# A change to a kernel

A Trainium2 kernel in raw Bass. Each change is traced through the code before it is run; then its result is given, and at the end why.

## The inputs

From the reference program:

~~~python
D_MODEL = 1024
BATCH = 1
SEQ = 2048
DEPTH = 1
POOL_WINDOWS = (2, 4, 8, 16)
POOL_GROUP = D_MODEL // 16
D_A = POOL_GROUP * len(POOL_WINDOWS)
N_HEADS = 8
HEAD_DIM = 64
D_B = N_HEADS * HEAD_DIM
Q_BLOCK = 128
SSM_GROUP = 16
D_C = D_MODEL // 4
SSM_GROUPS = D_C // SSM_GROUP
SSM_STATE = 64
DT_MIN = 0.001
DT_MAX = 0.1
DEEPNORM_ALPHA = (2.0 * DEPTH) ** 0.25
DEEPNORM_BETA = (8.0 * DEPTH) ** -0.25
LN_EPS = 1e-5
N_BRANCHES = 3
IN_SIZES = (D_A, D_A,
            D_B, D_B, D_B,
            N_HEADS,
            D_B,
            D_C, D_C,
            N_BRANCHES * D_MODEL)
IN_SPLITS = tuple(int(v) for v in np.cumsum(IN_SIZES)[:-1])
D_IN = int(sum(IN_SIZES))
F_OFFSET = D_A * 2 + D_B * 3
kernel_name = "hybrid_pool_fox_s5_gated_deepnorm"
~~~

The reference program's inputs, by name, type and shape:

~~~text
x: float32 [1, 2048, 1024]
w_in: float32 [1, 1024, 6152]
b_in: float32 [1, 6152]
pool_w: float32 [1, 4, 64, 64]
pool_scale: float32 [1, 256]
ssm_a_re: float32 [1, 16, 64]
ssm_a_im: float32 [1, 16, 64]
ssm_log_dt: float32 [1, 16]
ssm_b_re: float32 [1, 16, 64, 16]
ssm_b_im: float32 [1, 16, 64, 16]
ssm_c_re: float32 [1, 16, 16, 64]
ssm_c_im: float32 [1, 16, 16, 64]
ssm_d: float32 [1, 256]
w_glu: float32 [1, 256, 256]
b_glu: float32 [1, 256]
w_up_a: float32 [1, 256, 1024]
w_up_b: float32 [1, 512, 1024]
w_up_c: float32 [1, 256, 1024]
w_out: float32 [1, 1024, 1024]
ln_g: float32 [1, 1024]
ln_b: float32 [1, 1024]
~~~

## The kernel

This version passes the check below. Parts that the changes do not touch are left out, as marked.

~~~python
from contextlib import ExitStack
import numpy as np
import concourse.bass as bass
from concourse import mybir
F32 = mybir.dt.float32
F32R = mybir.dt.float32r
BF16 = mybir.dt.bfloat16
ACT = mybir.ActivationFunctionType
ALU = mybir.AluOpType
AX_X = mybir.AxisListType.X
P = 128
D = 1024
S = 2048
KT = D // P
HALF = S // 2
BANK = 512
NCH = HALF // BANK
WINDOWS = (2, 4, 8, 16)
HEADS = 8
HD = 64
D_B = HEADS * HD
D_C = D // 4
GROUPS, GC = 16, 16
TAU = 8
CHUNKS = HALF // TAU
ALPHA = 2.0 ** 0.25
EPS = 1e-5
T_ZC, T_ZA, T_SIL, T_QKV, T_GATE = 2, 2, 8, 12, 24
T_SIL0 = T_ZC + T_ZA
T_QKV0 = T_SIL0 + T_SIL
T_HALF = T_QKV0 + T_QKV
F_LOW = 32
TWO_PI = 6.283185307179586
# ... lines 34 to 46 stand in the diff
        def sem(name):
            return ctx.enter_context(nc.semaphore(name))
        wf_raw = sb("wf_raw", [P, KT, HEADS])
# ... lines 50 to 64 stand in the diff
        zs_y = zs_flat.rearrange("p (t c) -> p t c", t=TAU)
        glu_v = zs_flat.rearrange("p (e t) -> p e t", e=2)
# ... lines 67 to 73 stand in the diff
        kern = xw[0:GC, :, 0:P]
        fcum = m_in[0:HEADS].rearrange("p g c -> p (g c)")
        bx, by, cx, cy, bb, bw = (sb(n, [P, GROUPS, GC]) for n in ("bx", "by", "cx", "cy", "bb", "bw"))
        dT = sb("dT", [GC, GROUPS])
# ... lines 78 to 92 left out
        z_stored = [sem(f"z_stored{i}") for i in range(2)]
# ... lines 94 to 104 left out
        uses, at = {}, 0
        for hf in range(2):
            first = (("pool", 4), ("in_table", 4), ("kern", 4), ("v", 4))
# ... lines 108 to 244 left out
        def _(dve):
# ... lines 246 to 330 left out
            def state_inputs(hf):
# ... lines 332 to 335 left out
                for i in range(4):
                    ps = bank("v", hf, i)
                    src = ps[:].rearrange("p (g c) -> p g c", g=4)
# ... lines 339 to 629 left out
        def _(pool):
# ... lines 631 to 725 left out
            for hf in range(2):
# ... lines 727 to 741 left out
                for j in reversed(range(6)):
                    d = 1 << j
                    n = CHUNKS // (2 * d) - 1
                    combine(hf, j, slice(3 * d, 3 * d + 2 * d * (n - 1) + 1, 2 * d),
                            slice(2 * d, 2 * d + 2 * d * (n - 1) + 1, 2 * d), n)
# ... lines 747 to 754 stand in the diff
            pool.wait_ge(pool_stored, 64)
            pool.wait_ge(glu_stored, 64)
            pool.wait_ge(f_stored, 16)
def fill_plan():
# ... lines 759 to 770 left out
    ends, splits, done = {s: [] for s in slots}, {s: [] for s in slots}, 0
    splits["start"].append(1)
    for n, s in enumerate(slots):
        before, done = done, done + counts[s]
# ... lines 775 to 781 left out
Q_TILES = S // P
PHASE_HEADS = HEADS // 2
G_TILES = T_GATE // PHASE_HEADS
FILL_SHORT = (9, 6)
# ... lines 786 to 792 stand in the diff
            return ctx.enter_context(nc.sbuf_tensor(name, shape, dt))
        def sem(name):
            return ctx.enter_context(nc.semaphore(name))
# ... lines 796 to 807 stand in the diff
        row_sum = sb("row_sum", [P, Q_TILES])
# ... lines 809 to 817 left out
        gw_loaded = [sem(f"gw_loaded{i}") for i in range(2)]
        passed = [sem(f"passed{i}") for i in range(3)]
        g_stored = [sem(f"g_stored{i}") for i in range(NCH)]
# ... lines 821 to 840 stand in the diff
            w_rows = io["w_tiles"].rearrange("m p (k c) -> (m p) k c", c=P)
            def load_w(first_row, par):
                sp.dma_start(gw_raw[par][:], w_rows[bass.ds(first_row, P)]).then_inc(gw_loaded[par], 16)
            def store(row, now, m2, c):
                sp.wait_ge(g_ready, m2 + (NCH + 1))
# ... lines 846 to 852 left out
            for phase in range(2):
                now = (1 - phase) * HALF
                m0 = phase * T_GATE
                with sp.Fori(0, T_GATE // 2 - 1) as i:
                    for u in range(2):
                        for c in range(NCH):
                            store(i * (2 * P) + u * P, now, i * 4 + (m0 * 2 + 2 * u + c), c)
                        sp.wait_ge(g_done, i * 4 + (m0 * 2 + 2 * u + 2))
# ... lines 861 to 867 stand in the diff
                        if phase == 0 and u == 1:
                            sp.wait_ge(x_lo_used, NCH * T_GATE - NCH + c + 1)
                            for k in range(0, KT, 2):
                                rows = io["xT"][k * P:(k + 2) * P].rearrange("(k p) t -> p k t", p=P)
# ... lines 872 to 878 stand in the diff
                sp.wait_ge(g_stored[c], 16 * (2 * T_GATE + 1))
            sp.wait_ge(early_loaded, 16 * EARLY)
        @block.gpsimd
        def _(pool):
            def load_kq(q_row):
                for half in (slice(0, HD), slice(HD, P)):
                    pool.dma_start(k_ll[half].bitcast(F32), scr["qkvT"][bass.ds(q_row + D_B, HD)]).then_inc(kq_loaded, 16)
                    pool.dma_start(q_st[half].bitcast(F32), scr["qkvT"][bass.ds(q_row, HD)]).then_inc(kq_loaded, 16)
            def load_v(q_row):
                pool.dma_start(vT[:], scr["qkvT"][bass.ds(q_row + 2 * D_B, HD)]).then_inc(v_loaded, 16)
            def load_f(h):
                pool.dma_start(f_row[:], scr["fcum"][bass.ds(h, 1)].partition_broadcast(P)).then_inc(f_loaded, 16)
            def store_y(h8, row, p):
                pool.wait_ge(y_ready, h8 + (p + 1))
                pool.dma_start(scr["mixT"][bass.ds(row, HD), p * 2 * P:(p + 1) * 2 * P],
                               y_out[p % 2][:]).then_inc(y_stored, 16)
# ... lines 895 to 903 stand in the diff
                pool.wait_ge(s_full, h * S_PIECES + S_PIECES)
                load_kq(h * HD + HD)
                store_y(h * 8, h * HD + 2 * P, 6)
                load_v(h * HD + HD)
                pool.wait_ge(s_free, h * S_PIECES + S_PIECES)
# ... lines 909 to 930 stand in the diff
                    act.wait_ge(g_done, at(G_TILES * NCH, piece + 1))
                    act.wait_ge(g_stored[c], at(G_TILES * 16, 16 * (j + 1)))
                    act.sem_inc(passed[0])
                    act.activation(g_out[c][:], g_ps[c][:], ACT.Tanh, scale=0.5,
                                   bias=g_bias[:, bass.ds(in_phase(G_TILES, j), 1)]).then_inc(g_ready, 1)
            def low_rows(at, p):
                act.wait_ge(o_full, at(8, p + 1))
                act.activation(o_low[:], o_ps[HD:P, 0, :], ACT.Copy).then_inc(o_low_ready, 1)
            def split_kq(loaded):
                act.wait_ge(kq_loaded, loaded)
                act.activation(k_hh[:], k_ll[:].bitcast(F32), ACT.Copy).then_inc(k_hi, 1)
                act.activation(q_tmp[HD:P], q_st[HD:P].bitcast(F32), ACT.Copy, scale=HD ** -0.5).then_inc(q_hi_tmp, 1)
# ... lines 943 to 953 stand in the diff
                        for k in range(KT):
# ... lines 955 to 985 stand in the diff
            def split_w(at, j):
                dve.wait_ge(gw_split_hi, at(G_TILES, j + 1))
                dve.tensor_tensor(gw_lo[j % 2][:], gw_raw[j % 2][:], gw_hi[j % 2][:].bitcast(F32),
                                  ALU.subtract).then_inc(gw_split, 1)
# ... lines 990 to 1008 left out
            def split_kq(n):
                dve.wait_ge(k_hi, n)
                dve.tensor_tensor(k_ll[:], k_ll[:].bitcast(F32), k_hh[:].bitcast(F32),
                                  ALU.subtract).then_inc(k_lo, 1)
                dve.wait_ge(q_hi_tmp, n)
                dve.scalar_tensor_tensor(q_st[HD:P], q_st[HD:P].bitcast(F32), HD ** -0.5, q_tmp[HD:P].bitcast(F32),
                                         ALU.mult, ALU.subtract).then_inc(q_lo, 1)
            def before(phase):
# ... lines 1017 to 1019 left out
                else:
                    for c in range(NCH):
                        for k in range(KT):
                            cols = slice(c * BANK, (c + 1) * BANK)
# ... lines 1024 to 1043 stand in the diff
                    if t % 2 == 1:
                        dve.wait_ge(p_ready, at(Q_TILES, t + 1))
                        dve.reciprocal(row_inv[:, t - 1:t + 1], row_sum[:, t - 1:t + 1]).then_inc(inv_ready, 1)
                    for n, k0, keys in pieces(t):
                        dve.wait_ge(t_hi, at(PT_USES, n + 3))
# ... lines 1049 to 1059 stand in the diff
        def _(pe):
            def queries(at, t, part=slice(None)):
                for n, k0, keys in pieces(t)[part]:
                    if n >= 3:
                        pe.wait_ge(s_free, at(S_PIECES, n - 2))
# ... lines 1065 to 1082 left out
            def values(at, p):
# ... lines 1084 to 1093 left out
                pe.sem_inc(passed[2])
                for a in range(2):
# ... lines 1096 to 1106 stand in the diff
                            piece, r = divmod(filled[0], 3 * KT)
                            j, c = divmod(piece, NCH)
                            k, (w, x) = ((r, (gw_hi, x_lo)) if r < KT else
# ... lines 1110 to 1146 left out
                            values(at, t // 2 - 1)
                        turn(at, t, fill)
# ... lines 1149 to 1178 stand in the diff
        ln_g, ln_b = sb("ln_g", [P, D]), sb("ln_b", [P, D])
        stats = [sb(f"stats{m}", [P, 2, 6]) for m in range(2)]
# ... lines 1181 to 1183 left out
        u_ps = [ctx.enter_context(nc.psum_tensor(f"u_ps{i}", [P, 4, BLOCK], F32)) for i in range(2)]
        h_ps = [ctx.enter_context(nc.psum_tensor(f"h_ps{m}", [P, D], F32)) for m in range(2)]
# ... lines 1186 to 1198 stand in the diff
            body(0, True, False)
# ... lines 1200 to 1208 stand in the diff
            def load_mix(b):
                for g in range(YG):
                    for dst, src in ((mix[g], scr["mixT"]), (sil[g], scr["silT"])):
                        rows = src[g * (D // YG):(g + 1) * (D // YG)].rearrange("(k p) t -> p k t", p=P)
                        sp.dma_start(dst[:], rows[:, :, bass.ds(b * BLOCK, BLOCK)]).then_inc(mix_loaded[g], 16)
            gates = scr["gateT"].rearrange("(g d p) t -> d p g t", g=3, p=P)
            def load_gate(b, d):
                sp.dma_start(gate[d % RING][:], gates[d][:, :, bass.ds(b * BLOCK, BLOCK)]
                             ).then_inc(gate_loaded[d % RING], 16)
# ... lines 1218 to 1227 stand in the diff
                load_wu(i)
            def body(b, first, last):
                if not first and not last:
                    sp.wait_ge(y_split, b * YG + YG)
                    load_mix(b + 1)
                for d in range(KT):
                    sp.wait_ge(m_split, b * KT + (d + 1))
                    if d + RING < KT:
                        load_gate(b, d + RING)
                    elif not last:
                        load_gate(b + 1, d + RING - KT)
                    if first and d < KT // 2:
                        for k in range(2 * d, 2 * d + 2):
                            sp.dma_start(wo_raw[:, k, :], io["w_out"][:, k, :]).then_inc(wo_loaded[k // 2], 16)
                if first:
                    load_mix(1)
            blocks(sp, body)
        @block.scalar
        def _(act):
# ... lines 1247 to 1257 stand in the diff
            def root(b, m):
                act.wait_ge(h_var, b * 2 + (m + 1))
                act.activation(rstd[m][:], mean_var[m][:, 1:2], ACT.Sqrt).then_inc(h_root, 1)
            def body(b, first, last):
                for d in range(KT):
                    if first:
                        if d + EARLY < KT:
                            split_wu(d + EARLY)
                    elif d == 3:
                        root(b - 1, 1)
                    act.wait_ge(merged, b * KT + (d + 1))
                    act.activation(m_hi[:, d], gate[d % RING][:, 0], ACT.Copy, scale=0.5).then_inc(m_high, 1)
                    if first and d >= KT // 2:
# ... lines 1271 to 1297 stand in the diff
                                         ALU.subtract).then_inc(m_split, 1)
# ... lines 1299 to 1328 left out
            def body(b, first, last):
                if not first:
                    residual(b - 1, 1)
                for d in range(KT):
                    dve.wait_ge(lifted, b * KT + (d + 1))
                    dve.wait_ge(gate_loaded[d % RING], b * 32 + 16 * (d // RING + 1))
# ... lines 1335 to 1340 stand in the diff
                        normalise(b - 1, 1).then_inc(h_norm, 1)
                    g = gate[d % RING]
                    dve.wait_ge(weighted, b * KT + (d + 1))
                    dve.tensor_tensor(g[:, 0], g[:, 0], g[:, 1], ALU.add).then_inc(part_sum, 1)
                    if d:
                        split_m(b, d - 1)
                    dve.wait_ge(part_sum, b * KT + (d + 1))
# ... lines 1348 to 1362 stand in the diff
            done = BLOCKS * 8
            normalise(BLOCKS - 1, 1).then_inc(h_rstd, 1)
            dve.wait_ge(ln_loaded, 32)
# ... lines 1366 to 1370 left out
        def _(pe):
            def body(b, first, last):
                for d in range(KT):
                    if first:
                        pe.wait_ge(wu_split, d + 1)
                    if not first or d >= 2:
                        pe.wait_ge(weighted, b * KT + (d - 1))
                    for n, (k0, k1) in enumerate(BRANCH_K):
# ... lines 1379 to 1385 stand in the diff
                    mm.then_inc(lifted, 1)
                if not first:
                    pe.wait_ge(h_sum, b * 2)
                for m in range(2):
                    tok = slice(m * P, (m + 1) * P)
                    for k in range(KT):
# ... lines 1392 to 1398 stand in the diff
                                               w[:, k, c * BANK:(c + 1) * BANK], start=(k == 0 and j == 0),
# ... lines 1400 to 1403 left out
        def _(pool):
            def load_x(b, m):
                pool.dma_start(x_t[m][:], io["x_tok"][bass.ds(b * BLOCK + m * P, P)]).then_inc(xt_loaded[m], 16)
            def finish(b, m, last):
                pool.wait_ge(h_norm, b * 2 + (m + 1))
                if not (last and m == 1):
                    pool.tensor_tensor(x_t[m][:], x_t[m][:], ln_g[:], ALU.mult).then_inc(h_scaled, 1)
                    pool.wait_ge(h_scaled, b * 2 + (m + 1))
                    pool.tensor_tensor(x_t[m][:], x_t[m][:], ln_b[:], ALU.add).then_inc(h_out, 1)
                    pool.wait_ge(h_out, b * 2 + (m + 1))
                pool.dma_start(out[bass.ds(b * BLOCK + m * P, P)], x_t[m][:]).then_inc(out_stored[m], 16)
                pool.wait_ge(out_stored[m], b * 16 + 16)
                if not last:
                    load_x(b + 1, m)
# ... lines 1418 to 1431 stand in the diff
            pool.dma_start(ln_b[:], io["ln_b"].partition_broadcast(P)).then_inc(ln_loaded, 16)
            pool.wait_ge(ln_loaded, 32)
            blocks(pool, body)
def prelude(nc, ident, ident_b, mask):
    with nc.semaphore("made") as made, nc.Block() as block:
# ... lines 1437 to 1447 left out
SCRATCH = {"zcT": (D_C, S), "mixT": (D, S), "silT": (D, S), "qkvT": (3 * D_B, S), "gateT": (3 * D, S), "fcum": (HEADS, S)}
def hybrid_trunk(nc, io, out, stages=3):
    scr = {n: nc.dram_tensor(n, shape, F32, kind="Internal").ap() for n, shape in SCRATCH.items()}
    with ExitStack() as ctx:
        ident = ctx.enter_context(nc.sbuf_tensor("ident", [P, P], F32))
        mask = ctx.enter_context(nc.sbuf_tensor("mask", [P, P], BF16))
        ident_b = ctx.enter_context(nc.sbuf_tensor("ident_b", [P, P], BF16))
# ... lines 1455 to 1471 stand in the diff
    (za, ga, q, k, v, zf, gb, zc, gc, zg) = np.split(np.arange(cuts[-1]), cuts[:-1])
# ... lines 1473 to 1497 left out
def kernel(**inputs):
# ... lines 1499 to 1502 left out
    io = {n: nc.dram_tensor(f"in_{n}", a.shape, F32, kind="ExternalInput").ap() for n, a in arrays.items()}
# ... lines 1504 to 1507 left out
~~~

## The check

Each version is built for the chip and then run in the instruction-level simulator with its race detector on. The run must end, and the outputs must be finite and agree with the reference within bounds. A version can fail by a data race, a semaphore race, a deadlock, NaN or inf, wrong values, a read of memory that it has not written, or a refusal by the build. The simulator fills memory that was never written with NaN and refuses most reads of bytes that still belong to an earlier tile.

## Change 1, to the kernel above

~~~diff
--- before.py
+++ after.py
@@ -34,13 +34,45 @@
 PI_A = 6.28125
 PI_B = 0.0019350051879882812
 PI_C = TWO_PI - PI_A - PI_B
-EARLY = 3
+EARLY, EARLY_SPLIT = 3, 2
+BLOCK, YG = 2 * P, 4
+KEPT_BYTES = 4 * 2 * (16 + S // 2)
 ROUND = 1.5 * 2.0 ** 23
 def low_with_raw(nc, ctx, name, shape):
     low = ctx.enter_context(nc.sbuf_tensor(name, shape, F32R))
     raw = nc.alloc_sbuf_tensor_at(name + "_raw", shape, F32, offset=nc.sbuf_base - 4 * int(np.prod(shape[1:])))
     return low, raw
-def stage_project(nc, io, scr, ident, x_hi, x_lo, x_raw, w_hi, w_lo, w_raw):
+class Kept:
+    def __init__(self, nc, ctx, early_at):
+        homes = [nc.sbuf_base + i * KEPT_BYTES for i in range(4)]
+        ctx.enter_context(nc.sbuf_tensor("kept", [P, 4, KEPT_BYTES // 4], F32))
+        def at(name, home, shape, dt=F32, skip=0):
+            return nc.alloc_sbuf_tensor_at(name, shape, dt, offset=homes[home] + skip)
+        def sem(name):
+            return ctx.enter_context(nc.semaphore(name))
+        self.scratch = at("scratch", 0, [P, 2, HALF])
+        self.tmp = at("tmp", 1, [P, 2, 16 + HALF])
+        self.pool_u = [at(f"pool_u{i}", 2, [P, 16 + HALF], skip=i * 4 * (16 + HALF)) for i in range(2)]
+        self.xw = at("xw", 3, [P, GROUPS, CHUNKS + 1])
+        self.k_ll = at("k_ll", 0, [P, S], F32R)
+        self.q_st = at("q_st", 1, [P, S], F32R)
+        self.f_row = at("f_row", 2, [P, S])
+        self.vT = at("vT", 3, [HD, S])
+        self.q_tmp = at("q_tmp", 3, [P, S], F32R)
+        self.mix = [at(f"mix{g}", 0, [P, KT // YG, BLOCK], skip=g * 8 * P * (KT // YG)) for g in range(YG)]
+        self.sil = [at(f"sil{g}", 1, [P, KT // YG, BLOCK], skip=g * 8 * P * (KT // YG)) for g in range(YG)]
+        self.y_hi = at("y_hi", 2, [P, KT, BLOCK], F32R)
+        self.y_lo = at("y_lo", 3, [P, KT, BLOCK], F32R)
+        self.wu_at = early_at - 4 * KT * KT * P
+        self.wu_hi = nc.alloc_sbuf_tensor_at("wu_hi", [P, KT, KT, P], F32R, offset=self.wu_at)
+        self.early_raw = nc.alloc_sbuf_tensor_at("early_raw", [P, EARLY, KT, P], F32, offset=early_at)
+        self.early_lo = [nc.alloc_sbuf_tensor_at(f"wu_lo{i}", [P, KT, P], F32R, offset=early_at + i * KT * P * 4)
+                         for i in range(EARLY)]
+        self.kq_loaded, self.v_loaded, self.row_loaded = sem("kq_loaded"), sem("v_loaded"), sem("row_loaded")
+        self.mix_loaded = [sem(f"mix_loaded{g}") for g in range(YG)]
+        self.prod, self.y_high, self.y_split = sem("prod"), sem("y_high"), sem("y_split")
+        self.wu_high, self.wu_split = sem("wu_high"), sem("wu_split")
+def stage_project(nc, io, scr, kept, ident, x_hi, x_lo, x_raw, w_hi, w_lo, w_raw):
     with ExitStack() as ctx:
         def sb(name, shape, dt=F32):
             return ctx.enter_context(nc.sbuf_tensor(name, shape, dt))
@@ -50,15 +82,15 @@
         wf_st = sb("wf_st", [P, KT, P], F32R)
         f_bias = sb("f_bias", [HEADS, 1])
         bias = sb("bias", [P, T_HALF])
-        scratch = sb("scratch", [P, 2, HALF])
+        scratch = kept.scratch
         sig = sb("sig", [P, HALF])
         zout = [sb(f"zout{i}", [P, HALF]) for i in range(2)]
-        pool_u = [sb(f"pool_u{i}", [P, 16 + HALF]) for i in range(2)]
+        pool_u = kept.pool_u
         carry = sb("carry", [P, 2, 16])
         pool_w = sb("pool_w", [P, 2, P])
         pool_s = sb("pool_s", [P, 2])
         pool_edge = sb("pool_edge", [P, 2, 16])
-        tmp = sb("tmp", [P, 2, 16 + HALF])
+        tmp = kept.tmp
         pool_a, pool_b = tmp[:, 0, :], tmp[:, 1, :]
         zs = sb("zs", [P, 2, HALF])
         zs_flat = zs[:].rearrange("p j n -> p (j n)")
@@ -67,7 +99,7 @@
         u_sb = sb("u_sb", [P, GROUPS, CHUNKS])
         yT = u_sb[:].rearrange("p g c -> p (g c)").rearrange("p (j t) -> p j t", j=2)
         xs = sb("xs", [P, GROUPS, CHUNKS + 1])
-        xw = sb("xw", [P, GROUPS, CHUNKS + 1])
+        xw = kept.xw
         m_in = sb("m_in", [P, GROUPS, P])
         m_out = sb("m_out", [P, GROUPS, TAU + 1, GC])
         toep = sb("toep", [P, GROUPS, P])
@@ -747,8 +779,18 @@
                 pool.nop().then_inc(scanned, 1)
                 if hf == 1:
                     store_pooled(now, 1)
+                    stored = 8 * (T_SIL + T_QKV) + 8 * T_SIL
+                    pool.wait_ge(z_stored[0], stored + 16 * (D_B // P // 2) + 16)
+                    for half in (slice(0, HD), slice(HD, P)):
+                        pool.dma_start(kept.k_ll[half].bitcast(F32), scr["qkvT"][D_B:D_B + HD]).then_inc(kept.kq_loaded, 16)
+                        pool.dma_start(kept.q_st[half].bitcast(F32), scr["qkvT"][0:HD]).then_inc(kept.kq_loaded, 16)
+                    pool.wait_ge(z_stored[0], stored + 16 * (2 * D_B // P // 2) + 16)
+                    pool.dma_start(kept.vT[:], scr["qkvT"][2 * D_B:2 * D_B + HD]).then_inc(kept.v_loaded, 16)
                     pool.wait_ge(f_done, 1)
                     pool.dma_start(scr["fcum"], fcum).then_inc(f_stored, 16)
+                    pool.wait_ge(f_stored, 16)
+                    pool.wait_ge(pool_stored, 64)
+                    pool.dma_start(kept.f_row[:], scr["fcum"][0:1].partition_broadcast(P)).then_inc(kept.row_loaded, 16)
                 for e in range(2):
                     pool.wait_ge(glu_out, 2 * hf + e + 1)
                     store_mix(D_C + D_B + e * P, now, glu_v[:, e, :], glu_stored)
@@ -786,7 +828,7 @@
 FILL_START, FILL_END, FILL_TAIL, FILL_BETWEEN = 30, 16, 22, 3
 S_PIECES = sum(-(-(t + 1) // 4) for t in range(Q_TILES))
 PT_USES = 2 + S_PIECES
-def stage_attend(nc, io, scr, ident, ident_b, mask, x_hi, x_lo, x_raw, gw_hi, gw_lo, gw_raw, early_raw, early_at):
+def stage_attend(nc, io, scr, kept, ident, ident_b, mask, x_hi, x_lo, x_raw, gw_hi, gw_lo, gw_raw):
     fill_counts, fill_ends, w_splits = fill_plan()
     with ExitStack() as ctx:
         def sb(name, shape, dt=F32):
@@ -796,12 +838,8 @@
         g_bias = sb("g_bias", [P, T_GATE])
         g_out = [sb(f"g_out{i}", [P, BANK]) for i in range(NCH)]
         k_hh = sb("k_hh", [P, S], F32R)
-        k_ll = sb("k_ll", [P, S], F32R)
-        q_st = sb("q_st", [P, S], F32R)
-        q_tmp = sb("q_tmp", [P, S], F32R)
-        vT = sb("vT", [HD, S])
+        k_ll, q_st, q_tmp, vT, f_row = kept.k_ll, kept.q_st, kept.q_tmp, kept.vT, kept.f_row
         v_st = sb("v_st", [P, Q_TILES, 2 * HD], F32R)
-        f_row = sb("f_row", [P, S])
         s_sb = [sb(f"s_sb{i}", [P, S]) for i in range(2)]
         mx = [sb(f"mx{i}", [P, 4]) for i in range(2)]
         neg_max = [sb(f"neg_max{i}", [P, 1]) for i in range(2)]
@@ -821,20 +859,22 @@
         y_stored, y_free = sem("y_stored"), sem("y_free")
         x2_loaded = [[sem(f"x2_loaded{c}_{k}") for k in range(0, KT, 2)] for c in range(NCH)]
         x_lo_used, early_loaded = sem("x_lo_used"), sem("early_loaded")
-        (x2_hi, x2_split, gb_loaded, gb_half, gw_split_hi, gw_split, g_done, g_ready, kq_loaded, v_loaded, f_loaded, k_hi,
+        (x2_hi, x2_split, gb_loaded, gb_half, gw_split_hi, gw_split, g_done, g_ready, k_hi,
          k_lo, q_hi_tmp, q_hi, q_lo, s_full, s_free, max_ready, p_ready, t_full, t_hi, t_lo, inv_ready, o_full,
          o_low_ready, o_sum, y_ready) = (
             sem(n) for n in (
-                "x2_hi", "x2_split", "gb_loaded", "gb_half", "gw_split_hi", "gw_split", "g_done", "g_ready", "kq_loaded",
-                "v_loaded", "f_loaded", "k_hi", "k_lo", "q_hi_tmp", "q_hi", "q_lo", "s_full", "s_free", "max_ready",
+                "x2_hi", "x2_split", "gb_loaded", "gb_half", "gw_split_hi", "gw_split", "g_done", "g_ready", "k_hi", "k_lo", "q_hi_tmp", "q_hi", "q_lo", "s_full", "s_free", "max_ready",
                 "p_ready", "t_full", "t_hi", "t_lo", "inv_ready", "o_full", "o_low_ready", "o_sum", "y_ready"))
+        kq_loaded, v_loaded, f_loaded = kept.kq_loaded, kept.v_loaded, kept.row_loaded
         def pieces(t):
             n0 = sum(-(-(a + 1) // 4) for a in range(t))
             keys = (t + 1) * P
             return [(n0 + j, j * BANK, min(BANK, keys - j * BANK)) for j in range(-(-keys // BANK))]
+        def splits(slot, last):
+            return [j for j in w_splits[slot] if not (last and j == G_TILES)]
         def pieces_to(t):
             return pieces(t)[-1][0] + 1
-        assert nc.sbuf_base <= early_at
+        assert nc.sbuf_base <= kept.wu_at + 4 * (KT - EARLY_SPLIT) * KT * P
         block = ctx.enter_context(nc.Block())
         @block.sync
         def _(sp):
@@ -861,7 +901,7 @@
                         load_w(i * (2 * P) + (T_HALF + u + 2) * P, u)
                 if phase == 1:
                     for i in range(EARLY):
-                        sp.dma_start(early_raw[:, i].rearrange("p k c -> p (k c)"), io["w_up"][i]
+                        sp.dma_start(kept.early_raw[:, i].rearrange("p k c -> p (k c)"), io["w_up"][i]
                                      ).then_inc(early_loaded, 16)
                 for u in range(2):
                     for c in range(NCH):
@@ -872,7 +912,14 @@
                                 sp.dma_start(x_raw[:, k:k + 2, c * BANK:(c + 1) * BANK],
                                              rows[:, :, c * BANK:(c + 1) * BANK]).then_inc(x2_loaded[c][k // 2], 16)
                         store((T_GATE - 2 + u) * P, now, (m0 + T_GATE - 2 + u) * 2 + c, c)
-                    if phase == 0 or u == 0:
+                    if phase == 1 and u == 0:
+                        sp.wait_ge(s_full, HEADS * S_PIECES)
+                        sp.wait_ge(y_stored, 16 * (HEADS * 8 - 7))
+                        for g in range(YG):
+                            for dst, src in ((kept.mix[g], scr["mixT"]), (kept.sil[g], scr["silT"])):
+                                rows = src[g * (D // YG):(g + 1) * (D // YG)].rearrange("(k p) t -> p k t", p=P)
+                                sp.dma_start(dst[:], rows[:, :, 0:BLOCK]).then_inc(kept.mix_loaded[g], 16)
+                    if phase == 0:
                         sp.wait_ge(g_done, (m0 + T_GATE - 1 + u) * 2)
                         load_w((T_HALF + u) * P, u)
             for c in range(NCH):
@@ -895,9 +942,6 @@
                 pool.wait_ge(y_stored, h8 * 16 + 16 * (p + 1))
                 pool.sem_inc(y_free, 1)
             pool.sem_inc(y_free, 2)
-            load_kq(0)
-            load_v(0)
-            load_f(0)
             with pool.Fori(0, HEADS - 1) as h:
                 for p in range(6):
                     store_y(h * 8, h * HD + 2 * P, p)
@@ -909,22 +953,20 @@
                 load_f(h + 1)
                 store_y(h * 8, h * HD + 2 * P, 7)
             for p in range(8):
-                if p == 6:
-                    pool.wait_ge(s_full, HEADS * S_PIECES)
-                    load_kq(HEADS * HD)
                 store_y((HEADS - 1) * 8, (HEADS - 1) * HD + 2 * P, p)
         def phases(eng, before, body):
             for phase in range(2):
                 before(phase)
-                with eng.Fori(0, PHASE_HEADS) as i:
-                    body(lambda k, c: i * k + (c + phase * PHASE_HEADS * k), lambda k, c: i * k + c)
+                with eng.Fori(0, PHASE_HEADS - phase) as i:
+                    body(lambda k, c: i * k + (c + phase * PHASE_HEADS * k), lambda k, c: i * k + c, False)
+            body(lambda k, c: (HEADS - 1) * k + c, lambda k, c: (PHASE_HEADS - 1) * k + c, True)
         @block.scalar
         def _(act):
             def split_w(at, j):
                 act.wait_ge(gw_loaded[j % 2], at(G_TILES * 8, 16 * (j // 2 + 1)))
                 act.activation(gw_hi[j % 2][:], gw_raw[j % 2][:], ACT.Copy).then_inc(gw_split_hi, 1)
-            def gates(at, in_phase, slot):
-                for j in w_splits[slot]:
+            def gates(at, in_phase, slot, last=False):
+                for j in splits(slot, last):
                     split_w(at, j)
                 for piece in fill_ends[slot]:
                     j, c = divmod(piece, NCH)
@@ -943,11 +985,11 @@
                 act.activation(q_st[0:HD], q_st[0:HD].bitcast(F32), ACT.Copy, scale=HD ** -0.5).then_inc(q_hi, 1)
             def before(phase):
                 if phase == 0:
+                    split_kq(64)
+                    act.sem_inc(gw_split_hi, 1)
                     act.wait_ge(gb_loaded, 16)
                     act.activation(g_bias[:], g_bias[:], ACT.Copy, scale=0.5).then_inc(gb_half, 1)
                     act.wait_ge(gb_half, 1)
-                    act.sem_inc(gw_split_hi, 1)
-                    split_kq(64)
                 else:
                     act.wait_ge(g_done, NCH * T_GATE)
                     for c in range(NCH):
@@ -955,31 +997,39 @@
                             cols = slice(c * BANK, (c + 1) * BANK)
                             act.wait_ge(x2_loaded[c][k // 2], 16)
                             act.activation(x_hi[:, k, cols], x_raw[:, k, cols], ACT.Copy).then_inc(x2_hi, 1)
-            def body(at, in_phase):
+            def body(at, in_phase, last):
                 for b in range(2):
                     act.wait_ge(t_full, at(PT_USES, b + 1))
                     act.activation(v_st[:, 8 * b:8 * b + 8, 0:HD], t_ps[b][:].rearrange("p (t d) -> p t d", t=8),
                                    ACT.Copy).then_inc(t_hi, 1)
-                gates(at, in_phase, "start")
+                gates(at, in_phase, "start", last)
                 for t in range(Q_TILES):
                     act.wait_ge(max_ready, at(Q_TILES, t + 1))
                     row = s_sb[t % 2][:, 0:(t + 1) * P]
                     act.activation(row, row, ACT.Exp, bias=neg_max[t % 2][:],
                                    accum_out=row_sum[:, t:t + 1]).then_inc(p_ready, 1)
-                    gates(at, in_phase, (t, 0))
+                    gates(at, in_phase, (t, 0), last)
                     if t % 2 == 0 and t >= 2:
                         low_rows(at, t // 2 - 1)
                     for j, (n, k0, keys) in enumerate(pieces(t)):
                         if j:
-                            gates(at, in_phase, (t, j))
+                            gates(at, in_phase, (t, j), last)
                         act.wait_ge(t_full, at(PT_USES, n + 3))
                         act.activation(pt_hi[:, k0 // P:(k0 + keys) // P, (t % 2) * P:(t % 2 + 1) * P],
                                        t_ps[n % 2][:, 0:keys].rearrange("p (k q) -> p k q", q=P),
                                        ACT.Copy).then_inc(t_hi, 1)
-                gates(at, in_phase, "end")
-                split_kq(at(64, 128))
+                gates(at, in_phase, "end", last)
+                if last:
+                    act.wait_ge(early_loaded, 16 * EARLY)
+                    for i in range(EARLY_SPLIT):
+                        act.activation(kept.wu_hi[:, KT - 1 - i], kept.early_raw[:, i], ACT.Copy).then_inc(kept.wu_high, 1)
+                    for g in range(YG):
+                        act.wait_ge(kept.prod, g + 1)
+                        act.activation(group(kept.y_hi, g), kept.mix[g][:], ACT.Copy).then_inc(kept.y_high, 1)
+                else:
+                    split_kq(at(64, 128))
                 low_rows(at, 7)
-                gates(at, in_phase, "tail")
+                gates(at, in_phase, "tail", last)
             phases(act, before, body)
         @block.vector
         def _(dve):
@@ -1024,20 +1074,20 @@
                             dve.wait_ge(x2_hi, c * KT + k + 1)
                             dve.tensor_tensor(x_lo[:, k, cols], x_raw[:, k, cols], x_hi[:, k, cols].bitcast(F32),
                                               ALU.subtract).then_inc(x2_split, 1)
-            def body(at, in_phase):
+            def body(at, in_phase, last):
                 for b in range(2):
                     dve.wait_ge(t_hi, at(PT_USES, b + 1))
                     v8 = v_st[:, 8 * b:8 * b + 8, :]
                     dve.tensor_tensor(v8[:, :, HD:], t_ps[b][:].rearrange("p (t d) -> p t d", t=8),
                                       v8[:, :, 0:HD].bitcast(F32), ALU.subtract).then_inc(t_lo, 1)
-                for j in w_splits["start"]:
+                for j in splits("start", last):
                     split_w(at, j)
                 dve.wait_ge(f_loaded, at(16, 16))
                 logits(at, 0)
                 for t in range(Q_TILES):
                     if t + 1 < Q_TILES:
                         logits(at, t + 1)
-                    for j in w_splits[t, 0]:
+                    for j in splits((t, 0), last):
                         split_w(at, j)
                     if t % 2 == 0 and t >= 2:
                         output(at, t // 2 - 1)
@@ -1049,11 +1099,18 @@
                         part = (slice(None), slice(k0 // P, (k0 + keys) // P), slice((t % 2) * P, (t % 2 + 1) * P))
                         dve.tensor_tensor(pt_lo[part], t_ps[n % 2][:, 0:keys].rearrange("p (k q) -> p k q", q=P),
                                           pt_hi[part].bitcast(F32), ALU.subtract).then_inc(t_lo, 1)
-                for j in w_splits["end"]:
+                for j in splits("end", last):
                     split_w(at, j)
-                split_kq(at(1, 2))
+                if last:
+                    for i in range(EARLY_SPLIT):
+                        dve.wait_ge(kept.wu_high, i + 1)
+                        dve.tensor_tensor(kept.early_lo[i][:], kept.early_raw[:, i],
+                                          kept.wu_hi[:, KT - 1 - i].bitcast(F32), ALU.subtract).then_inc(kept.wu_split, 1)
+                    split_y(dve, kept, 0)
+                else:
+                    split_kq(at(1, 2))
                 output(at, 7)
-                for j in w_splits["tail"]:
+                for j in splits("tail", last):
                     split_w(at, j)
             phases(dve, before, body)
         @block.tensor
@@ -1096,11 +1153,7 @@
                     last = pe.transpose(o_ps[0:HD, 1, a * P:(a + 1) * P],
                                         row_inv[:, 2 * p + a:2 * p + a + 1].broadcast_to([P, HD]), ident[:])
                 last.then_inc(o_full, 1)
-            pe.sem_inc(g_ready, NCH)
-            for phase in range(2):
-                with pe.Fori(0, PHASE_HEADS) as i:
-                    def at(k, c):
-                        return i * k + (c + phase * PHASE_HEADS * k)
+            def head(at, phase):
                     filled = [0]
                     def fill(slot):
                         for _ in range(fill_counts[slot]):
@@ -1149,30 +1202,41 @@
                     fill("end")
                     values(at, 7)
                     fill("tail")
-BLOCK = 2 * P
+            pe.sem_inc(g_ready, NCH)
+            for phase in range(2):
+                with pe.Fori(0, PHASE_HEADS - phase) as i:
+                    head(lambda k, c: i * k + (c + phase * PHASE_HEADS * k), phase)
+            head(lambda k, c: (HEADS - 1) * k + c, 1)
 BLOCKS = S // BLOCK
 RING = 4
-WO_POOL = 5
-YG = 4
 BRANCH_K = ((0, 2), (2, 6), (6, 8))
-def stage_merge(nc, io, scr, out, early_raw, early_at):
+def group(t, g):
+    return t[:, g * (KT // YG):(g + 1) * (KT // YG)]
+def split_y(dve, kept, b):
+    def finish(g):
+        dve.wait_ge(kept.y_high, b * YG + (g + 1))
+        dve.tensor_tensor(group(kept.y_lo, g), kept.mix[g][:], group(kept.y_hi, g).bitcast(F32),
+                          ALU.subtract).then_inc(kept.y_split, 1)
+    for g in range(YG):
+        dve.wait_ge(kept.mix_loaded[g], b * 32 + 32)
+        dve.tensor_tensor(kept.mix[g][:], kept.mix[g][:], kept.sil[g][:], ALU.mult).then_inc(kept.prod, 1)
+        if g:
+            finish(g - 1)
+    finish(YG - 1)
+def stage_merge(nc, io, scr, kept, out):
     with ExitStack() as ctx:
         def sb(name, shape, dt=F32):
             return ctx.enter_context(nc.sbuf_tensor(name, shape, dt))
         def sem(name):
             return ctx.enter_context(nc.semaphore(name))
-        wu_hi, wo_hi = sb("wu_hi", [P, KT, KT, P], F32R), sb("wo_hi", [P, KT, D], F32R)
-        wu_lo = [nc.alloc_sbuf_tensor_at(f"wu_lo{i}", [P, KT, P], F32R, offset=early_at + i * KT * P * 4)
-                 for i in range(EARLY)]
-        wu_raw = [early_raw[:, i] for i in range(EARLY)]
+        wu_hi, wo_hi = kept.wu_hi, sb("wo_hi", [P, KT, D], F32R)
+        wu_lo, wu_raw = list(kept.early_lo), [kept.early_raw[:, i] for i in range(EARLY)]
         for i in range(EARLY, KT):
             low, raw = low_with_raw(nc, ctx, f"wu_lo{i}", [P, KT, P])
             wu_lo.append(low)
             wu_raw.append(raw[:])
         wo_lo, wo_raw = low_with_raw(nc, ctx, "wo_lo", [P, KT, D])
-        mix = [sb(f"mix{g}", [P, KT // YG, BLOCK]) for g in range(YG)]
-        sil = [sb(f"sil{g}", [P, KT // YG, BLOCK]) for g in range(YG)]
-        y_hi, y_lo = sb("y_hi", [P, KT, BLOCK], F32R), sb("y_lo", [P, KT, BLOCK], F32R)
+        mix, sil, y_hi, y_lo = kept.mix, kept.sil, kept.y_hi, kept.y_lo
         m_hi, m_lo = sb("m_hi", [P, KT, BLOCK], F32R), sb("m_lo", [P, KT, BLOCK], F32R)
         gate = [sb(f"gate{i}", [P, 3, BLOCK]) for i in range(RING)]
         x_t = [sb(f"x_t{m}", [P, D]) for m in range(2)]
@@ -1186,13 +1250,14 @@
         wu_loaded = [sem(f"wu_loaded{i}") for i in range(EARLY, KT)]
         wo_loaded = [sem(f"wo_loaded{i}") for i in range(KT // 2)]
         gate_loaded = [sem(f"gate_loaded{i}") for i in range(RING)]
-        mix_loaded = [sem(f"mix_loaded{g}") for g in range(YG)]
+        mix_loaded, prod, y_high, y_split = kept.mix_loaded, kept.prod, kept.y_high, kept.y_split
+        wu_high, wu_split = kept.wu_high, kept.wu_split
         xt_loaded = [sem(f"xt_loaded{m}") for m in range(2)]
         out_stored = [sem(f"out_stored{m}") for m in range(2)]
-        (ln_loaded, passed, wu_high, wu_split, wo_high, wo_split, wo_split_v, prod, y_high, y_split, lifted, weighted, part_sum, merged,
+        (ln_loaded, passed, wo_high, wo_split, lifted, weighted, part_sum, merged,
          m_high, m_split, h_full, h_sum, h_stats, h_mean, h_var, h_root, h_rstd, h_norm, h_scaled, h_out) = (
             sem(n) for n in (
-                "ln_loaded", "passed", "wu_high", "wu_split", "wo_high", "wo_split", "wo_split_v", "prod", "y_high", "y_split", "lifted",
+                "ln_loaded", "passed", "wo_high", "wo_split", "lifted",
                 "weighted", "part_sum", "merged", "m_high", "m_split", "h_full", "h_sum", "h_stats", "h_mean",
                 "h_var", "h_root", "h_rstd", "h_norm", "h_scaled", "h_out"))
         def blocks(eng, body):
@@ -1200,9 +1265,7 @@
             with eng.Fori(1, BLOCKS - 1) as b:
                 body(b, False, False)
             body(BLOCKS - 1, False, True)
-        def group(t, g):
-            return t[:, g * (KT // YG):(g + 1) * (KT // YG)]
-        assert nc.sbuf_base <= early_at
+        assert nc.sbuf_base <= kept.wu_at
         block = ctx.enter_context(nc.Block())
         @block.sync
         def _(sp):
@@ -1218,10 +1281,9 @@
             def load_wu(i):
                 sp.dma_start(wu_raw[i].rearrange("p k c -> p (k c)"), io["w_up"][i]
                              ).then_inc(wu_loaded[i - EARLY], 16)
-            load_mix(0)
             load_gate(0, 0)
+            load_wu(EARLY)
             load_gate(0, 1)
-            load_wu(EARLY)
             for d in range(2, RING):
                 load_gate(0, d)
             for i in range(EARLY + 1, KT):
@@ -1247,11 +1309,11 @@
             def split_wu(i):
                 if i >= EARLY:
                     act.wait_ge(wu_loaded[i - EARLY], 16)
-                act.activation(wu_hi[:, i], wu_raw[i], ACT.Copy).then_inc(wu_high, 1)
+                act.activation(wu_hi[:, KT - 1 - i], wu_raw[i], ACT.Copy).then_inc(wu_high, 1)
             def split_wo(k):
                 act.wait_ge(wo_loaded[k // 2], 32)
                 act.activation(wo_hi[:, k], wo_raw[:, k], ACT.Copy).then_inc(wo_high, 1)
-            def split_y(b):
+            def high_y(b):
                 for g in range(YG):
                     act.wait_ge(prod, b * YG + (g + 1))
                     act.activation(group(y_hi, g), mix[g][:], ACT.Copy).then_inc(y_high, 1)
@@ -1271,27 +1333,19 @@
                         for k in range(2 * d - KT, 2 * d - KT + 2):
                             split_wo(k)
                 if not last:
-                    split_y(b + 1)
+                    high_y(b + 1)
                 root(b, 0)
-            for i in range(EARLY):
+            for i in range(EARLY_SPLIT, EARLY):
                 split_wu(i)
-            split_y(0)
             blocks(act, body)
             root(BLOCKS - 1, 1)
         @block.vector
         def _(dve):
             def low(dst, src, hi, done):
                 dve.tensor_tensor(dst, src, hi.bitcast(F32), ALU.subtract).then_inc(done, 1)
-            def split_y(b):
-                def finish(g):
-                    dve.wait_ge(y_high, b * YG + (g + 1))
-                    low(group(y_lo, g), mix[g][:], group(y_hi, g), y_split)
-                for g in range(YG):
-                    dve.wait_ge(mix_loaded[g], b * 32 + 32)
-                    dve.tensor_tensor(mix[g][:], mix[g][:], sil[g][:], ALU.mult).then_inc(prod, 1)
-                    if g:
-                        finish(g - 1)
-                finish(YG - 1)
+            def low_wu(i):
+                dve.wait_ge(wu_high, i + 1)
+                low(wu_lo[i][:], wu_raw[i], wu_hi[:, KT - 1 - i], wu_split)
             def split_m(b, d):
                 dve.wait_ge(m_high, b * KT + (d + 1))
                 dve.scalar_tensor_tensor(m_lo[:, d], gate[d % RING][:, 0], 0.5, m_hi[:, d].bitcast(F32), ALU.mult,
@@ -1335,6 +1389,8 @@
                     flat = gate[d % RING][:].rearrange("p g t -> p (g t)")
                     dve.scalar_tensor_tensor(flat, flat, 1.0, u_ps[d % 2][:, 0:3].rearrange("p g t -> p (g t)"),
                                              ALU.add, ALU.mult).then_inc(weighted, 1)
+                    if first and d + EARLY < KT:
+                        low_wu(d + EARLY)
                     if not first and d == 3:
                         moments(b - 1, 1)
                     if not first and d == 5:
@@ -1348,15 +1404,16 @@
                     dve.tensor_tensor(g[:, 0], g[:, 0], g[:, 2], ALU.add).then_inc(merged, 1)
                 split_m(b, KT - 1)
                 if first:
-                    for k in range(WO_POOL, KT):
+                    for k in range(KT):
                         dve.wait_ge(wo_high, k + 1)
-                        low(wo_lo[:, k], wo_raw[:, k], wo_hi[:, k], wo_split_v)
+                        low(wo_lo[:, k], wo_raw[:, k], wo_hi[:, k], wo_split)
                 if not last:
-                    split_y(b + 1)
+                    split_y(dve, kept, b + 1)
                 residual(b, 0)
                 moments(b, 0)
                 normalise(b, 0).then_inc(h_norm, 1)
-            split_y(0)
+            for i in range(EARLY_SPLIT, EARLY):
+                low_wu(i)
             blocks(dve, body)
             residual(BLOCKS - 1, 1)
             moments(BLOCKS - 1, 1)
@@ -1379,7 +1436,7 @@
                         for k in range(k0, k1):
                             if d == 0 and k % (KT // YG) == 0:
                                 pe.wait_ge(y_split, b * YG + (k // (KT // YG) + 1))
-                            hi, lo = wu_hi[:, d, k, :], wu_lo[d][:, k, :]
+                            hi, lo = wu_hi[:, KT - 1 - d, k, :], wu_lo[d][:, k, :]
                             for j, (w, y) in enumerate(((hi, y_hi), (lo, y_hi), (hi, y_lo))):
                                 mm = pe.matmul(u_ps[d % 2][:, n, :], w, y[:, k, :],
                                                start=(k == k0 and j == 0), stop=(k == k1 - 1 and j == 2))
@@ -1392,7 +1449,7 @@
                         if m == 0:
                             pe.wait_ge(m_split, b * KT + (k + 1))
                             if first:
-                                pe.wait_ge(*((wo_split, k + 1) if k < WO_POOL else (wo_split_v, k + 1 - WO_POOL)))
+                                pe.wait_ge(wo_split, k + 1)
                         for j, (y, w) in enumerate(((m_hi, wo_hi), (m_hi, wo_lo), (m_lo, wo_hi))):
                             for c in range(2):
                                 mm = pe.matmul(h_ps[m][:, c * BANK:(c + 1) * BANK], y[:, k, tok],
@@ -1418,14 +1475,6 @@
             def body(b, first, last):
                 for m in range(2):
                     finish(b, m, last)
-            for i in range(KT):
-                pool.wait_ge(wu_high, i + 1)
-                pool.tensor_tensor(wu_lo[i][:], wu_raw[i], wu_hi[:, i].bitcast(F32),
-                                   ALU.subtract).then_inc(wu_split, 1)
-            for k in range(WO_POOL):
-                pool.wait_ge(wo_high, k + 1)
-                pool.tensor_tensor(wo_lo[:, k], wo_raw[:, k], wo_hi[:, k].bitcast(F32),
-                                   ALU.subtract).then_inc(wo_split, 1)
             for m in range(2):
                 load_x(0, m)
             pool.dma_start(ln_g[:], io["ln_g"].partition_broadcast(P)).then_inc(ln_loaded, 16)
@@ -1455,17 +1504,17 @@
         prelude(nc, ident, ident_b, mask)
         top = nc.sbuf_base + nc.sbuf_bytes_remaining
         early_at = top - EARLY * KT * P * 4
-        early_raw = nc.alloc_sbuf_tensor_at("early_raw", [P, EARLY, KT, P], F32, offset=early_at)
+        kept = Kept(nc, ctx, early_at)
         with ExitStack() as x_ctx:
             x_hi = x_ctx.enter_context(nc.sbuf_tensor("x_hi", [P, KT, HALF], F32R))
             x_lo, x_raw = low_with_raw(nc, x_ctx, "x_lo", [P, KT, HALF])
             w_hi = [x_ctx.enter_context(nc.sbuf_tensor(f"w_hi{i}", [P, KT, P], F32R)) for i in range(2)]
             w_lo, w_raw = zip(*(low_with_raw(nc, x_ctx, f"w_lo{i}", [P, KT, P]) for i in range(2)))
-            stage_project(nc, io, scr, ident, x_hi, x_lo, x_raw, w_hi, w_lo, w_raw)
+            stage_project(nc, io, scr, kept, ident, x_hi, x_lo, x_raw, w_hi, w_lo, w_raw)
             if stages > 1:
-                stage_attend(nc, io, scr, ident, ident_b, mask, x_hi, x_lo, x_raw, w_hi, w_lo, w_raw, early_raw, early_at)
+                stage_attend(nc, io, scr, kept, ident, ident_b, mask, x_hi, x_lo, x_raw, w_hi, w_lo, w_raw)
         if stages > 2:
-            stage_merge(nc, io, scr, out, early_raw, early_at)
+            stage_merge(nc, io, scr, kept, out)
 def lay_out(inputs):
     a = {k: np.asarray(v)[0] for k, v in inputs.items()}
     cuts = np.cumsum([256, 256, D_B, D_B, D_B, HEADS, D_B, D_C, D_C, 3 * D])
~~~

### Trace

1. Hunks in order.
- Constants and `Kept`: four homes of `KEPT_BYTES`, aliases, `wu_hi` at a fixed offset, twelve semaphores that live across stages.
- Project: `scratch`, `pool_u`, `tmp`, `xw` move into homes; the Pool queue preloads head 0's k, q, v and f.
- Attend: k_ll, q_st, q_tmp, vT, f_row become aliases; the last head is peeled, and drops its split of j=6 and its next-head `split_kq`; it gains wu splits 0 and 1 and block 0's y split; SP loads mix/sil early and drops one weight load.
- Merge: mix, sil, y and wu come from `Kept`; wu_hi is indexed `KT - 1 - i`; the wu/wo low parts move from Pool to DVE; `wo_split_v` goes.
- Top level: passes `kept`.

2. Homes. KEPT_BYTES = 4*2*(16+1024) = 8320. scratch is 8192, tmp 8320, two pool_u 8320, xw 16*129*4 = 8256; k_ll, q_st, f_row, vT, q_tmp are 8192 each. mix[g] is 2*256*4 = 2048 at skip g*8*128*2 = 2048g, so four fill 8192. vT and q_tmp share home 3: vT is `[HD, S]`, partitions 0-63, and the printed uses of q_tmp are `[HD:P]`. They are disjoint.

3. Space. Attend holds 1024 of constants, 33280 kept, 65536 x, 16384 w, and about 73000 of its own with the hidden tiles taken from their indexing: roughly 189.2 KB (thousands of bytes), against top - 12288 - 8192. That needs top near 209.8 KB. Old merge was about 197.8 KB plus 12288, so the passing version already needed top near 210.1 KB. New merge replaces 65536 by 33280 + 32768, a growth of 512 bytes, needing about 210.6 KB. The Trainium skill gives about 208 KiB usable, 212992. Project grows by 33280 - 33088 = 192. No overflow shows, though some declarations are hidden.

4. Does the preload read q/k before they are stored? Old half: 20 tiles, 10 per parity, 160 = 8*20. New half: 8 SiL tiles add 64 on parity 0. k head 0 is qkv tile 4, third on parity 0: 48 = 32+16. v is tile 8, fifth: 80 = 64+16. q tile 0 precedes. The counts match, given stores on zout[0] follow one another through buffer reuse. f_row waits `f_stored` 16 for its source and `pool_stored` 64 before covering pool_u.

5. Is a home still in use at the preload? tmp is VectorE's pooling scratch, used before the z tiles that the z_stored wait covers; xw is Pool's scan state, and Pool's wait for its last scan instruction stands in lines left out. For scratch the last reader in half 1 stands in lines left out; nothing printed orders it against the k_ll load except the z_stored wait. This stays open, and no printed line makes it a fault. Waiting on later z tiles holds back only glu stores, and the scan and pooling have already been delivered.

6. Attend counts. k/q: four loads give 64, matching `split_kq(64)`; `load_kq` for h+1 adds 64, matched by `at(64, 128)`. The deleted `load_kq(HEADS * HD)` matched the last `split_kq`, now skipped. f: 16 first, then 16 per head, `at(16, 16)`. Moving `sem_inc(gw_split_hi, 1)` after split_kq still leaves it before act's first split_w; act's own split_kq does not need it.

7. Peeling: Fori covers 4 heads then 3; the last body uses head 7 and in-phase 18+j. Dropping j=6 removes the consumer of the weight load that SP dropped at phase 1, u=0. Loop trips i=0..10 already load tiles up to 23 of the phase, so tile 47 has its weights.

8. Can SP's new wait deadlock? SP stores tile 46 first, then waits `s_full` 8*S_PIECES and y_stored 16*57. Act's last-head wait on `prod` stands before gates "tail". A head has 12 pieces of 24 matmuls, 288 in all. Tail has 22 and end 16, so end covers 250..266: piece 9 (tile 46, c=1) ends at 240, piece 10 at 264 in "end", only piece 11 in "tail". So SP gets tile 46's g_ready before act blocks; piece 10 needs g_stored of tile 46 only, which SP issues before its wait. Scores need s_free from DVE logits, which precede split_y. Store 57 is head 7, p=0, produced from output(0) at t=2. All reachable.

9. Do the mix loads read finished DRAM? Block 0 is columns 0:256. Store p writes `p * 2 * P`, so p=0 of head 7 is store 56+1 = 57, and store_y waits each store before the next. Other rows come from project, whose Pool block waits for its stores.

10. Reuse of homes at the end: mix covers k_ll and sil covers q_st after the last s_full, hence after the PE score reads and the splits feeding them. y_hi covers f_row: act waits `prod`, from DVE after its logits. y_lo covers vT and q_tmp: the vT transposes were consumed through t_hi before, and DVE's read of q_tmp raises `q_lo`, which PE waits for before the scores whose `s_full` DVE has waited for.

11. split_y: mix_loaded 32, mult, prod, act writes y_hi, y_high, then DVE's finish reads mix and y_hi. The same-engine read of mix is ordered through prod and y_high, which answers the skill's warning that the drain alone does not cover it.

12. wu early: early_loaded 48 is the sum of three loads, so every byte has landed. wu_hi rows 7 and 6 start at wu_at + 24576, the attend bound in the assert, so they touch no attend tile. DVE waits wu_high i+1, then writes early_lo in place.

13. Merge. Act continues with i=2 (wu_high 3), then d+3 in the first body. DVE at d=0 does low_wu(3) after `weighted`, needing wu_high 4, which act gives before waiting merged 1. At d=1, wu_high 5 comes after merged 1, already given. PE at d=3 needs wu_split 4, done at DVE d=0. At d=4, split 5 is done at DVE d=1. The cycle does not close.

14. wo: act splits k=0,1 at d=4 to k=6,7 at d=7; DVE runs all eight after split_m(7), before residual, while PE waits wo_split k+1. load_mix(1) still follows m_split 8; y_hi for block 1 is written after merged 8, hence after lifted 8. `group` and `split_y` are module globals, defined before any call. wu_hi is indexed KT-1-i at every writer and reader printed.

15. Weighing: the counts, order and space shown agree. The riskiest new access is the preload of k_ll over scratch, whose last reader is hidden; in the printed lines only the z_stored wait and queue position stand before it. The riskiest visible one, mix over k_ll, is closed by `sp.wait_ge(s_full, HEADS * S_PIECES)`. The forecast is a pass, with a race on scratch as the remaining way to fail.

Verdict before the run: it passes the check (chance of passing: 69 in 100).

### Result

The version passed the check. It also gave the right result on a Trainium2 chip.

## Why change 1 passed

A near version deadlocked:

~~~text
DeadlockException: Deadlock detected!
simulate(): machine quiescent with 17 timeline(s) still parked — deadlock:
  core 0 I-3647: parked on SemWait { wait: SyncWait { sync_type: semaphore, id: 197, ant_name: Some("g_ready"), wait_mode: sem_ge_imm, wait_value: Some(97), wait_reg: None }, receive_overhead_ns: 0 }
  core 0 I-3832: parked on SemWait { wait: SyncWait { sync_type: semaphore, id: 214, ant_name: Some("y_ready"), wait_mode: sem_ge_imm, wait_value: Some(64), wait_reg: None }, receive_overhead_ns: 8 }
[cut]
~~~

From that version to this one (the hunks that bear on the fault; 4 others are left out):

~~~diff
--- before.py
+++ after.py
@@ -871,4 +871,6 @@
             keys = (t + 1) * P
             return [(n0 + j, j * BANK, min(BANK, keys - j * BANK)) for j in range(-(-keys // BANK))]
+        def splits(slot, last):
+            return [j for j in w_splits[slot] if not (last and j == G_TILES)]
         def pieces_to(t):
             return pieces(t)[-1][0] + 1
@@ -964,6 +966,6 @@
                 act.wait_ge(gw_loaded[j % 2], at(G_TILES * 8, 16 * (j // 2 + 1)))
                 act.activation(gw_hi[j % 2][:], gw_raw[j % 2][:], ACT.Copy).then_inc(gw_split_hi, 1)
-            def gates(at, in_phase, slot):
-                for j in w_splits[slot]:
+            def gates(at, in_phase, slot, last=False):
+                for j in splits(slot, last):
                     split_w(at, j)
                 for piece in fill_ends[slot]:
@@ -1007,15 +1009,15 @@
                     act.activation(row, row, ACT.Exp, bias=neg_max[t % 2][:],
                                    accum_out=row_sum[:, t:t + 1]).then_inc(p_ready, 1)
-                    gates(at, in_phase, (t, 0))
+                    gates(at, in_phase, (t, 0), last)
                     if t % 2 == 0 and t >= 2:
                         low_rows(at, t // 2 - 1)
                     for j, (n, k0, keys) in enumerate(pieces(t)):
                         if j:
-                            gates(at, in_phase, (t, j))
+                            gates(at, in_phase, (t, j), last)
                         act.wait_ge(t_full, at(PT_USES, n + 3))
                         act.activation(pt_hi[:, k0 // P:(k0 + keys) // P, (t % 2) * P:(t % 2 + 1) * P],
                                        t_ps[n % 2][:, 0:keys].rearrange("p (k q) -> p k q", q=P),
                                        ACT.Copy).then_inc(t_hi, 1)
-                gates(at, in_phase, "end")
+                gates(at, in_phase, "end", last)
                 if last:
                     act.wait_ge(early_loaded, 16 * EARLY)
@@ -1086,5 +1088,5 @@
                     if t + 1 < Q_TILES:
                         logits(at, t + 1)
-                    for j in w_splits[t, 0]:
+                    for j in splits((t, 0), last):
                         split_w(at, j)
                     if t % 2 == 0 and t >= 2:
@@ -1098,5 +1100,5 @@
                         dve.tensor_tensor(pt_lo[part], t_ps[n % 2][:, 0:keys].rearrange("p (k q) -> p k q", q=P),
                                           pt_hi[part].bitcast(F32), ALU.subtract).then_inc(t_lo, 1)
-                for j in w_splits["end"]:
+                for j in splits("end", last):
                     split_w(at, j)
                 if last:
~~~

The easiest place to break was the weight pipeline at the peeled last head. SP now issues `load_w((T_HALF + u) * P, u)` only `if phase == 0`, so the load that stood after tile 46's stores in phase 1 (u = 0) is gone. Its consumer would be split j = 6 = `G_TILES` of head 7. For that split `act.wait_ge(gw_loaded[j % 2], at(G_TILES * 8, 16 * (j // 2 + 1)))` asks 7·48 + 64 = 400, the 25th load on parity 0; 48 tiles give 24 loads, 384 (phase 0's first two loads are not printed).

`return [j for j in w_splits[slot] if not (last and j == G_TILES)]` removes that split on both act and DVE.

The near version lacks it. Likely act stopped on that wait and DVE on `gw_split_hi`; the shown message names only the downstream waits. `g_ready` 97 is SP's `m2 + (NCH + 1)` with m2 = 94: tile 47, c = 0, piece 10 of the last head, whose tanh act never issued. `y_ready` 64 is Pool's store p = 7 of head 7, fed by `output(at, 7)` behind DVE's "end" splits. The exact slot of j = 6 is left out.

The rule comes from the code: a wait must not exceed the increments issued.

The trace in hindsight. The forecast was right. Step 7 decided it: "Dropping j=6 removes the consumer of the weight load that SP dropped." Step 8's piece counts (240, 264, 288) recount correctly and fit the message, which shows SP already past tile 46.

Step 5 is false in "holds back only glu stores": the fcum store and the `f_row` load stand after the same waits on the Pool queue.

Steps 3, 5, 6 and 10 rested partly on left-out lines. The build settles the space doubt of step 3; the race detector's pass settles in the simulator the open reuse of `scratch` by `k_ll`. The chip's right result is one run's evidence there, not proof of an ordering.

To carry over. When a loop's last trip is peeled and its prefetch dropped, compare the largest wait on that load's semaphore with the loads still issued, and check that every engine consuming the prefetch skips it too.
